# A change to a kernel

A Trainium2 kernel in raw Bass. Each change is traced through the code before it is run; then its result is given, and at the end why.

## The inputs

From the reference program:

~~~python
D_MODEL = 1024
BATCH = 1
SEQ = 128
DEPTH = 2
DEC_BATCH = 1
DEC_SEQ = 512
PAST_LEN = 128
GRID_W = 64
HEAD_DIM = 64
GQA_HEADS = 8
GQA_KV_HEADS = 2
GQA_GROUP = GQA_HEADS // GQA_KV_HEADS
GLA_HEADS = 4
GLA_DK = 64
GLA_DV = 128
GLA_RANK = 16
GLA_TAU = 16.0
GLA_CHUNK = 64
DIFF_HEADS = 4
DIFF_DV = 2 * HEAD_DIM
N_BRANCH = 3
BRANCH_W = 512
FFN_HIDDEN = ((8 * D_MODEL + 3 * 256 - 1) // (3 * 256)) * 256
ROPE_THETA = 10000.0
Q_BLOCK = 128
EPS = 1e-6
SPLIT_SIZES = (
    GQA_HEADS * HEAD_DIM, GQA_KV_HEADS * HEAD_DIM, GQA_KV_HEADS * HEAD_DIM,
    GLA_HEADS * GLA_DK, GLA_HEADS * GLA_DK, GLA_HEADS * GLA_DV, 2 * GLA_RANK, GLA_HEADS * GLA_DV,
    DIFF_HEADS * 2 * HEAD_DIM, DIFF_HEADS * 2 * HEAD_DIM, DIFF_HEADS * DIFF_DV,
    N_BRANCH * D_MODEL,
)
N_IN = sum(SPLIT_SIZES)
kernel_name = 'hybrid_diffusion_gqa_gla_diffattn_step'
~~~

The reference program's inputs, by name, type and shape:

~~~text
x_prompt: float32 [1, 128, 1024]
x_sample: float32 [1, 512, 1024]
c: float32 [1, 1024]
cache_gqa_k: float32 [1, 2, 128, 2, 64]
cache_gqa_v: float32 [1, 2, 128, 2, 64]
state_gla: float32 [1, 2, 2, 4, 64, 128]
cache_diff_k: float32 [1, 2, 128, 4, 2, 64]
cache_diff_v: float32 [1, 2, 128, 4, 128]
c_ctx: float32 [1024]
w_mod: float32 [2, 1024, 6144]
b_mod: float32 [2, 6144]
norm1: float32 [2, 1024]
norm2: float32 [2, 1024]
w_in: float32 [2, 1024, 6944]
gqa_q_norm: float32 [2, 64]
gqa_k_norm: float32 [2, 64]
gla_alpha_up: float32 [2, 2, 16, 256]
gla_alpha_bias: float32 [2, 2, 256]
gla_out_norm: float32 [2, 128]
diff_q_norm: float32 [2, 64]
diff_k_norm: float32 [2, 64]
diff_lambda: float32 [2, 4, 64]
diff_sub_norm: float32 [2, 128]
w_branch: float32 [2, 3, 512, 1024]
w_out: float32 [2, 1024, 1024]
w_ffn_in: float32 [2, 1024, 5632]
w_ffn_out: float32 [2, 2816, 1024]
~~~

## The kernel

This version passes the check below. Parts that the changes do not touch are left out, as marked.

~~~python
import math
from contextlib import ExitStack, contextmanager
import numpy as np
import concourse.bass as bass
from concourse import mybir
F32 = mybir.dt.float32
F32R = mybir.dt.float32r
I32 = mybir.dt.int32
ACT = mybir.ActivationFunctionType
ALU = mybir.AluOpType
AX = mybir.AxisListType
ds = bass.ds
P = 128
# ... lines 14 to 21 left out
POS = [0, 1, 3, 4, 2]
T = 2 * HALF
HD = 64
# ... lines 25 to 44 left out
class Signal:
    def __init__(self, sem):
        self.sem, self.base, self.local = sem, 0, 0
    def step(self, ins, by=1):
        ins.then_inc(self.sem, by)
# ... lines 50 to 76 left out
class Stages:
    def __init__(self, nc, ctx):
        self.nc, self.ctx, self.sem_sets, self.turn, self.sems = nc, ctx, ([], []), 0, {}
# ... lines 80 to 87 left out
        small = [x1 + 30720]
        def place(name, shape):
            t = at(name, shape, small[0])
            small[0] += -(-4 * int(np.prod(shape[1:])) // 32) * 32
# ... lines 92 to 95 left out
        self.mod = place("mod", [P, 48, 2])
# ... lines 97 to 190 left out
        assert small[0] + 16512 <= 229344
        self.ps = ctx.enter_context(nc.psum_tensor("ps", [P, 8, 512], F32))
    def at(self, name, shape, offset, dt=F32):
        return self.nc.alloc_sbuf_tensor_at(name, shape, dt, offset=16512 + offset)
    def sem(self, name):
        if name not in self.sems:
            pool, used = self.sem_sets[self.turn], len(self.sems) - sum(n in SOFTWARE_DMA for n in self.sems)
# ... lines 198 to 200 left out
            if len(pool) == used:
                pool.append(self.ctx.enter_context(self.nc.semaphore(f"set{self.turn}_{used}")))
# ... lines 203 to 205 left out
    def block(self):
# ... lines 207 to 209 left out
        for first in [n for n in nums if n - 1 not in nums]:
            end = next(n for n in range(first + 1, first + 257) if n not in nums)
            self.nc.gpsimd.sem_clear(range(first, end))
        self.sems, self.turn = {}, 1 - self.turn
# ... lines 214 to 217 left out
def high_part(nc, m, act, slot, loaded, used=None):
    act.wait_ge(m.sem(f"slab_loaded{slot}"), loaded)
    if used is not None:
# ... lines 221 to 238 left out
def next_low(engine, m, eng, nxt, to=None):
    eng.wait_ge(m.sem("next_high"), 1)
    engine.tensor_tensor((m.wL[:, 0, :] if to is None else to)[:, 0:nxt[0]], m.raw[:, 0, 0:nxt[0]], m.wH[:, 0, 0:nxt[0]].bitcast(F32),
# ... lines 242 to 297 left out
def mod_slab(nc, pe, m, s, loaded, bank, at=None):
    pe.wait_ge(m.sem(f"mod_loaded{s % 4}"), 16 * loaded)
    return mod_groups(nc, m, m.modw[s % 4], bank, (s % 2) * W256 if at is None else at)
# ... lines 301 to 308 left out
def turn_mod(nc, m, n, bank, at=0):
    for t in range(n):
        last = nc.tensor.matmul(m.ps[:, bank, at + 2 * t:at + 2 * t + 2], m.mrow[:, t // 4, (t % 4) * P:(t % 4 + 1) * P],
                                m.sel[:, :], start=True, stop=True)
    return last
def add_mod_bias(nc, m, L, bank, t, n, at=0):
    return nc.vector.tensor_tensor(m.mod[:, t:t + n, :],
                                   m.ps[:, bank, at:at + 2 * n].rearrange("p (t c) -> p t c", c=2),
                                   m.mb[:, L, t:t + n].unsqueeze(2).broadcast_to([P, n, 2]), ALU.add)
def affine(nc, m, dve, order, L, n):
    first = (8, 32)[n]
    done = order.step(nc.vector.tensor_scalar(m.aff[:, n, :, :], m.mod[:, first:first + KT, :], 1.0, None, ALU.add))
# ... lines 321 to 325 left out
        last = nc.tensor.matmul(m.ps[:, bank + col // 512, col % 512:col % 512 + P],
                                m.n_st[:, 5 + n:6 + n].broadcast_to([P, P]), m.cst[:, K_ID:K_ID + P],
                                start=True, stop=True)
    return last
def shift(engine, m, which, k, buf):
    for c, seg in enumerate(segments(buf)):
        ins = engine.tensor_scalar(seg, seg, m.aff[:, which, k, c:c + 1], m.mod[:, (0, 24)[which] + k, c:c + 1],
                                   ALU.mult, ALU.add)
    return ins
# ... lines 335 to 344 left out
        last = nc.tensor.matmul(m.ps[:, 2 * pair + n, 0:HALF], m.g_au[0:32, dr, hp * P:(hp + 1) * P],
                                m.lr[0:32, n * HALF:(n + 1) * HALF], start=True, stop=True)
# ... lines 347 to 375 left out
    _, _, ke, eq, ek = unit_buffers(m, u)
    b = m.g_t[u % 3]
    last = slice(CH - 1, CH) if UNITS[u][1] == 0 else slice(0, 1)
# ... lines 379 to 393 left out
    last = slice(CH - 1, CH) if UNITS[u][1] == 0 else slice(0, 1)
# ... lines 395 to 421 left out
def gla(nc, m, d, L, ahead):
# ... lines 423 to 427 left out
    with m.block() as block:
# ... lines 429 to 512 left out
        def _(pe):
# ... lines 514 to 535 left out
            def scores(a):
                hp, tt = a // TT, a % TT
                pe.wait_ge(m.sem("ke_rows"), 4)
                if a >= 1:
                    pe.wait_ge(m.sem("a_masked"), a)
                for dr in range(2):
                    qd, ki, *_ = unit_buffers(m, 2 * hp + dr)
                    for hh in range(2):
                        h = slice(64 * hh, 64 * hh + 64)
                        last = nc.tensor.matmul(m.ps[:, 6 + hh, dr * P:(dr + 1) * P], tok(ki[h, :], tt), tok(qd[h, :], tt),
                                                start=True, stop=True)
                last.then_inc(m.sem("a_done"), 1)
            def outputs(a):
# ... lines 549 to 558 left out
                for dr in range(2):
                    qd = unit_buffers(m, 2 * hp + dr)[0]
                    for turn in range(2):
                        for hh in range(2):
                            half = (hh + turn) % 2
# ... lines 564 to 585 left out
            scores(0)
# ... lines 587 to 589 left out
            for a in range(2 * TT):
                if a + 1 < 2 * TT:
                    scores(a + 1)
# ... lines 593 to 605 left out
        def _(dve):
            order = Signal(m.sem("dve_order"))
            def chain(u, part):
# ... lines 609 to 613 left out
                for n in part:
# ... lines 615 to 620 left out
                    ins = nc.vector.scalar_tensor_tensor(
                        out=g_s[:, to, :], in0=g_s[:, idx, :], scalar=m.g_dec[:, u, chunk_pos(idx):chunk_pos(idx) + 1],
                        in1=ds_at(idx), op0=ALU.mult, op1=ALU.add)
                    if n < 8:
                        order.step(ins)
                    else:
                        ins.then_inc(m.sem("state_done"), 1)
# ... lines 628 to 684 left out
def project_attention(nc, m, d, L):
    slabs = attention_slabs()
    n, begin = len(slabs), 2
    group = [sum(part for _, _, part in slabs[:s]) for s in range(n)]
# ... lines 689 to 701 left out
    def consumed(s):
        if slabs[s][2] == 0:
            return m.sem("half_done"), sum(part == 0 for _, _, part in slabs[:s + 1])
        return m.sem("tile_done"), 5 * group[s] + 5
    with m.block() as block:
        @block.sync
        def _(sp):
# ... lines 709 to 714 left out
            for s in range(4, n):
                sp.wait_ge(m.sem("low_ready"), s - 1)
                load_attention_slab(sp, m, d, L, s, m.sem(f"slab_loaded{raw_slot(s)}"))
                for j in {5: (2, 3), 6: (4, 5), 7: (6, 7)}.get(s, ()):
# ... lines 719 to 736 left out
        def _(act):
# ... lines 738 to 774 left out
            turn = 0
# ... lines 776 to 779 left out
            for s in range(begin, n):
                if begin < s < n - 1:
                    high(s + 1)
                for tt in range(TT):
# ... lines 784 to 793 left out
                    for after, buf, b, tiles, stored, _ in turns.get(s, ()):
                        if after == tt:
                            act.wait_ge(m.sem("turned"), turn + 1)
                            if stored:
                                act.wait_ge(m.sem(f"k_stored{stored - 1}"), 16)
                            nc.scalar.activation(buf[:, b, 0:tiles, :].rearrange("p t c -> p (t c)"),
                                                 m.ps[:, 6:8, :].rearrange("p b c -> p (b c)")[:, 0:tiles * P], ACT.Copy,
                                                 scale=(HD ** -0.5 if turn < 8 else 1.0)
                                                 ).then_inc(m.sem("turned_copied"), 1)
                            turn += 1
                if s in units_at and slabs[s][2]:
                    act.wait_ge(m.sem("tile_copied"), 5 * group[s] + 5)
                for q in units_at.get(s, ()):
# ... lines 807 to 809 left out
        def _(dve):
            order = Signal(m.sem("dve_order"))
            dve.sem_inc(m.sem("low_ready"), begin + 1)
            def norm(q):
# ... lines 814 to 839 left out
                for b in range(nb):
                    xb = x[:, b, :, :].rearrange("p t (g u f) -> p (t g) u f", u=2, f=16)
                    tb = m.r_t[:, b * T:(b + 1) * T].rearrange("p (g u f) -> p g u f", u=2, f=16)[:, :, ::-1, :]
                    ins = nc.vector.tensor_tensor(xb, xb, tb, ALU.add)
                    if q == 4 or b == 0:
                        done = order.step(ins)
                if q == 4:
                    dve.wait_ge(*done)
                    for h in range(2):
                        ins = nc.vector.tensor_copy(m.kv[:, 10, 0:TT, (1 - h) * HD:(2 - h) * HD],
                                                    m.kv[:, 8, 0:TT, h * HD:(h + 1) * HD])
                ins.then_inc(m.sem("normed"), 1)
# ... lines 852 to 856 left out
            for s in range(begin, n):
                if s < n - 1:
                    low(s + 1)
                if s in add_at:
                    p = add_at.index(s)
                    dve.wait_ge(m.sem("mod_turned"), p + 1)
                    add_mod_bias(nc, m, L, 5, 16 + 4 * p, 4).then_inc(m.sem("mod_added"), 1)
                for q in units_at.get(s, ()):
                    norm(q)
        @block.tensor
        def _(pe):
            turn = 0
            pe.sem_inc(m.sem("half_done"), 1)
            pe.sem_inc(m.sem("tile_done"), TT)
            def mod(j):
# ... lines 872 to 881 left out
            for s in range(begin, n):
                pe.wait_ge(m.sem("low_ready"), s + 1)
                _, cols, part = slabs[s]
                for tt in range(TT):
                    t = 5 * group[s] + tt
                    if slabs[s][2] == 0 or slabs[s][1] == W256:
                        pe.wait_ge(m.sem("tile_copied"), t - 4)
                    wh = m.wH[:, s % 2, :].rearrange("p (k c) -> p k c", c=cols)
                    wl = m.wL[:, s % 2, :].rearrange("p (k c) -> p k c", c=cols)
                    last = row_part(nc, m, wh, wl, tt, t % TT, cols, part)
                    if part:
                        last.then_inc(m.sem("tile_done"), 1)
                    elif tt == TT - 1:
                        last.then_inc(m.sem("half_done"), 1)
                    if (s, tt) in mod_at:
                        mod(mod_at[s, tt])
                    elif (s, tt) in turn_at:
                        turn_mods(turn_at.index((s, tt)))
                    for after, buf, b, tiles, _, normed in turns.get(s, ()):
                        if after == tt:
                            pe.wait_ge(m.sem("normed"), normed)
                            if tiles > TT:
                                pe.wait_ge(m.sem("caches"), 6 * 16)
                            if turn:
                                pe.wait_ge(m.sem("turned_copied"), turn)
                            for t in range(tiles):
                                to = POS[t] if turn < 4 else t
                                last = nc.tensor.transpose(m.ps[:, 6 + to // 4, (to % 4) * P:(to % 4 + 1) * P],
                                                           buf[:, b, t, :], m.cst[:, K_ID:K_ID + P])
                            last.then_inc(m.sem("turned"), 1)
                            turn += 1
KEYS = [[0, 1, 2, 3, TT], [TT, 0, 1, 2, 3]]
def attention(nc, m, d, L, nxt):
    more = L + 1 < DEPTH
    steps = []
    for qt in range(CTX):
        for j in range(4):
            steps += [("gqa", qt, j), ("diff", qt, j)]
        steps.append(("ctx gqa" if qt < 2 else "ctx diff", CTX, 2 * (qt % 2)))
    S = len(steps)
    kind_of = [kind for kind, _, _ in steps]
    e_blocks = {"gqa": 10, "diff": 5, "ctx gqa": 4, "ctx diff": 2}
    o_blocks = {"gqa": 1, "diff": 1, "ctx gqa": 2, "ctx diff": 2}
    parts_of = {"gqa": 2, "diff": 1, "ctx gqa": 1, "ctx diff": 1}
    mods = [(L, 16 + j) for j in range(4)] + ([(L + 1, j) for j in range(8)] if more else [])
    mod_at = {1 + (2 if more else 3) * j: j for j in range(len(mods))}
    turn_at = {s + 1: j // 2 for s, j in mod_at.items() if j % 2 == 1}
    chunks, of_step = [], []
    def add_chunk(first, n, o, mod, by, turn=None):
        c = len(chunks)
        chunks.append((first, n, o, mod, by, sum(x[4] == by for x in chunks) + 1, turn))
        of_step[-1].append(c)
    for s, kind in enumerate(kind_of):
        of_step.append([])
        n, o = e_blocks[kind], s - 1 if s else None
        first = 0
# ... lines 938 to 943 stand in the diff
        if s in turn_at:
            add_chunk(0, 0, None, None, "dve", turn_at[s])
    of_step.append([])
    add_chunk(0, 0, S - 1, None, "dve")
    e_count = [sum(parts_of[k] for k in kind_of[:s]) for s in range(S)]
    o_chunk = {x[2]: c for c, x in enumerate(chunks) if x[2] is not None}
    mod_chunk = {x[3]: c for c, x in enumerate(chunks) if x[3] is not None}
    turn_chunk = {x[6]: c for c, x in enumerate(chunks) if x[6] is not None}
    squares = [sum({"diff": 1, "ctx diff": 2}.get(k, 0) for k in kind_of[:s]) for s in range(S)]
    def freed(c):
        return m.sem({"act": "chunk_copied_act", "dve": "chunk_copied_dve"}[chunks[c][4]]), chunks[c][5]
    def done_of(c):
# ... lines 956 to 963 stand in the diff
        flat_set = score_set(s)
        return bass.AP(flat_set.tensor, flat_set.offset, [list(flat_set.ap[0]), [896, 2], [1, T]])
    def quad(s):
        flat_set = score_set(s)
        return bass.AP(flat_set.tensor, flat_set.offset, [list(flat_set.ap[0]), [1024, 2], [P, 2], [1, P]])
    def quad_st(s):
        kind, _, j = steps[s]
        return m.a_q[:, (0 if kind == "ctx gqa" else 2) + j // 2, :]
    with m.block() as block:
        @block.sync
        def _(sp):
            for j, (layer, slab) in enumerate(mods):
                if j >= 4:
                    sp.wait_ge(m.sem("slab_used"), j - 3)
                load_mod(sp, m, d, layer, slab)
            for j in range(2):
                next_load(sp, m, nxt, j, "slab_used", len(mods) - 3 + j)
            next_loaded(sp, m, nxt)
        @block.tensor
        def _(pe):
            def scores(s):
                kind, qt, j = steps[s]
                b = 3 * (s % 2)
                if s >= 2:
                    pe.wait_ge(m.sem("exp_done"), 2 * (s - 2) + 2)
                low, high = slice(0, 64), slice(64, 128)
                if qt < CTX:
                    if kind == "gqa":
                        qb, pos, kb = j, POS[qt], ((8, 10), (10, 8))[j // 2]
                    else:
                        qb, pos, kb = 4 + j, qt, (j, j)
                    nc.tensor.matmul(m.ps[:, b + 1, 0:P], m.rq[low, qb, pos, :], m.kv[low, kb[0], TT, :],
                                     start=True, stop=True).then_inc(m.sem("tail_scored"), 1)
                    nc.tensor.matmul(m.ps[:, b + 2, :], m.rq[high, qb, pos, :],
                                     m.kv[high, kb[1], 0:4, :].rearrange("p t c -> p (t c)"), start=True, stop=True)
                    nc.tensor.matmul(m.ps[:, b, :], m.rq[low, qb, pos, :],
                                     m.kv[low, kb[0], 0:4, :].rearrange("p t c -> p (t c)"), start=True, stop=True)
                    pe.wait_ge(m.sem("tail_scored"), sum(x[1] < CTX for x in steps[:s + 1]))
                    last = nc.tensor.matmul(m.ps[:, b + 1, 384:512], m.rq[high, qb, pos, :], m.kv[high, kb[1], TT, :],
                                            start=True, stop=True)
                else:
                    for i in range(2):
                        for half, h in enumerate((low, high)):
                            if kind == "ctx gqa":
                                qb, pos, kb = j + i, POS[CTX], ((8, 10), (10, 8))[j // 2][half]
                            else:
                                qb, pos, kb = 4 + j + i, CTX, j + i
                            last = nc.tensor.matmul(m.ps[:, b + 2 * half, i * P:(i + 1) * P], m.rq[h, qb, pos, :],
                                                    m.kv[h, kb, CTX, :], start=True, stop=True)
                last.then_inc(m.sem("scores"), 1)
            def values(s, out):
                kind, qt, j = steps[s]
                for c in of_step[s]:
                    if chunks[c][1]:
                        pe.wait_ge(*freed(c))
                eT = m.eT[:, s % 2, :, :]
                if kind == "gqa":
                    v = slice(j // 2 * HD, (j // 2 + 1) * HD)
                    for n in range(5):
                        for half in range(2):
                            last = nc.tensor.matmul(out[half * HD:(half + 1) * HD, 0:P], m.kv[:, 9, KEYS[half][n], v],
                                                    eT[:, 5 * half + n, :], start=(n == 0), stop=(n == 4))
                elif kind == "diff":
                    for n in range(5):
                        last = nc.tensor.matmul(out[:, 0:P], eT[:, n, :], m.kv[:, 4 + j, KEYS[0][n], :],
                                                start=(n == 0), stop=(n == 4))
                elif kind == "ctx gqa":
                    v = slice(j // 2 * HD, (j // 2 + 1) * HD)
                    for i in range(2):
                        for half in range(2):
                            last = nc.tensor.matmul(out[half * HD:(half + 1) * HD, i * P:(i + 1) * P], m.kv[:, 9, CTX, v],
                                                    eT[:, 2 * half + i, :], start=True, stop=True)
                else:
                    for i in range(2):
                        last = nc.tensor.matmul(out[:, i * P:(i + 1) * P], eT[:, i, :], m.kv[:, 4 + j + i, CTX, :],
                                                start=True, stop=True)
                return last
            scores(0)
            scores(1)
            for i in range(S + 2):
                if i + 2 < S:
                    scores(i + 2)
# ... lines 1046 to 1053 stand in the diff
                        for j in range(n):
                            b = first + j
                            last = nc.tensor.transpose(bank(c)[:, j * P:(j + 1) * P], m.e[:, s % 3, b * P:(b + 1) * P],
                                                       m.cst[:, K_ID:K_ID + P])
                    if o is not None:
                        last = values(o, bank(c)[:, n * P:])
                    if turn is not None:
                        pe.wait_ge(*freed(mod_chunk[2 * turn + 1]))
                        for t in range(4):
# ... lines 1063 to 1069 stand in the diff
        @block.gpsimd
        def _(pool):
            for s, (kind, qt, j) in enumerate(steps):
                if kind in ("diff", "ctx diff"):
                    for i in range(1 if kind == "diff" else 2):
                        pool.wait_ge(m.sem("o_squared"), squares[s] + i + 1)
                        o = m.rq[:, 4 + j + i, qt, :]
                        nc.gpsimd.tensor_tensor(o, o, m.subn[:, L, :], ALU.mult).then_inc(m.sem("pool_order"), 1)
        @block.scalar
        def _(act):
            def exp(s, half):
                if half == 0:
                    act.wait_ge(m.sem("maximum"), s + 1)
                    if s >= 3:
                        act.wait_ge(m.sem("chunk_done"), turned(s - 3))
                if steps[s][1] < CTX:
                    ins = nc.scalar.activation(m.e[:, s % 3, half * T:(half + 1) * T], both(s)[:, half, :], ACT.Exp,
                                               bias=m.a_st[:, s, half:half + 1], accum_out=m.a_st[:, s, 2 + half:3 + half])
                else:
                    for n in (2 * half, 2 * half + 1):
                        ins = nc.scalar.activation(m.e[:, s % 3, n * P:(n + 1) * P], quad(s)[:, n // 2, n % 2, :], ACT.Exp,
                                                   bias=quad_st(s)[:, n:n + 1], accum_out=quad_st(s)[:, 4 + n:5 + n])
                ins.then_inc(m.sem("exp_done"), 1)
            def copy(s, c):
                first, n, o, mod, by, _, _ = chunks[c]
                if mod is not None:
                    act.wait_ge(m.sem("slab_used"), mod + 1)
                    if mod >= 8:
                        act.wait_ge(m.sem("chunk_done"), done_of(turn_chunk[mod // 2 - 4]))
                    nc.scalar.activation(m.mrow[:, mod % 8 // 2, (mod % 2) * W256:(mod % 2 + 1) * W256],
                                         bank(c)[:, 0:W256], ACT.Copy).then_inc(m.sem("chunk_copied_act"), 1)
                elif by == "act":
                    act.wait_ge(m.sem("chunk_done"), done_of(c))
                    ins = nc.scalar.activation(m.eT[:, s % 2, first:first + n, :].rearrange("p t c -> p (t c)"),
                                               bank(c)[:, 0:n * P], ACT.Copy)
                    if o is not None:
                        _, qt, j = steps[o]
                        ins = nc.scalar.activation(m.rq[:, j, POS[qt], :], bank(c)[:, n * P:(n + 1) * P], ACT.Copy)
                    ins.then_inc(m.sem("chunk_copied_act"), 1)
            def square(s):
                kind, qt, j = steps[s]
                act.wait_ge(*freed(o_chunk[s]))
                for i in range(1 if kind == "diff" else 2):
                    g, n = (j + i) * TT + qt, squares[s] + i
                    if n >= 2:
                        act.wait_ge(m.sem("o_squared"), n - 1)
                    nc.scalar.activation(m.o_sq[:, n % 2, :], m.rq[:, 4 + j + i, qt, :], ACT.Square,
                                         accum_out=m.sml[:, g:g + 1]).then_inc(m.sem("o_squared"), 1)
            exp(0, 0)
            exp(0, 1)
            for i in range(S + 2):
                own = [c for c in of_step[i - 1] if chunks[c][4] == "act"] if i else []
                if i + 1 < S:
                    exp(i + 1, 0)
                for c in own[:1]:
                    copy(i - 1, c)
                if i + 1 < S:
# ... lines 1127 to 1129 left out
                if i >= 3 and kind_of[i - 3] in ("diff", "ctx diff"):
# ... lines 1131 to 1133 left out
            square(S - 1)
        @block.vector
        def _(dve):
            order = Signal(m.sem("dve_order"))
            def maximum(s):
                dve.wait_ge(m.sem("scores"), s + 1)
                if steps[s][1] < CTX:
                    ins = nc.vector.tensor_reduce(m.a_st[:, s, 0:2], both(s), AX.X, ALU.max, negate=True)
                else:
                    ins = nc.vector.tensor_reduce(quad_st(s)[:, 0:4].rearrange("p (b j) -> p b j", b=2), quad(s),
                                                  AX.X, ALU.max, negate=True)
                ins.then_inc(m.sem("maximum"), 1)
            def weigh(s):
                kind = kind_of[s]
                a = m.a_st[:, s, :]
                e = m.e[:, s % 3, :]
                if kind == "gqa":
# ... lines 1151 to 1160 left out
                    done = order.step(nc.vector.reciprocal(a[:, 4:6], a[:, 2:4]))
                    dve.wait_ge(*done)
                    done = order.step(nc.vector.scalar_tensor_tensor(out=a[:, 6:7], in0=a[:, 2:3], scalar=m.nlam[:, L, 0:1],
                                                                     in1=a[:, 5:6], op0=ALU.mult, op1=ALU.mult))
                    dve.wait_ge(*done)
                    tail_, main = slice(T, T + P), slice(T + P, 2 * T)
                    nc.vector.scalar_tensor_tensor(out=e[:, 0:512], in0=e[:, main], scalar=a[:, 6:7], in1=e[:, 0:512],
                                                   op0=ALU.mult, op1=ALU.add)
                    nc.vector.scalar_tensor_tensor(out=e[:, 512:T], in0=e[:, tail_], scalar=a[:, 6:7], in1=e[:, 512:T],
                                                   op0=ALU.mult, op1=ALU.add).then_inc(m.sem("e_ready"), 1)
                    return done
                a = quad_st(s)
                done = order.step(nc.vector.reciprocal(a[:, 8:12], a[:, 4:8]))
                dve.wait_ge(*done)
                if kind == "ctx gqa":
                    eq = e[:, 0:512].rearrange("p (n c) -> p n c", n=4)
                    nc.vector.tensor_tensor(eq, eq, a[:, 8:12].unsqueeze(2).broadcast_to([P, 4, P]), ALU.mult
                                            ).then_inc(m.sem("e_ready"), 1)
                    return done
                done = order.step(nc.vector.scalar_tensor_tensor(out=a[:, 12:14], in0=a[:, 4:6], scalar=m.nlam[:, L, 0:1],
                                                                 in1=a[:, 10:12], op0=ALU.mult, op1=ALU.mult))
                dve.wait_ge(*done)
                for j in range(2):
                    first, second = e[:, j * P:(j + 1) * P], e[:, (2 + j) * P:(3 + j) * P]
                    ins = nc.vector.scalar_tensor_tensor(out=first, in0=second, scalar=a[:, 12 + j:13 + j], in1=first,
                                                         op0=ALU.mult, op1=ALU.add)
                ins.then_inc(m.sem("e_ready"), 1)
                return done
            def out(s, src):
                kind, qt, j = steps[s]
                if kind == "gqa":
                    return nc.vector.tensor_copy(m.rq[:, j, POS[qt], :], src[:, 0:P])
                if kind == "diff":
                    return nc.vector.tensor_scalar(m.rq[:, 4 + j, qt, :], src[:, 0:P], m.a_st[:, s, 4:5], None, ALU.mult)
                src = src[:, 0:2 * P].rearrange("p (j c) -> p j c", j=2)
                if kind == "ctx gqa":
                    return nc.vector.tensor_copy(m.rq[:, j:j + 2, POS[CTX], :], src)
                inv = quad_st(s)[:, 8:10].unsqueeze(2).broadcast_to([P, 2, P])
                return nc.vector.tensor_tensor(m.rq[:, 4 + j:6 + j, CTX, :], src, inv, ALU.mult)
            maximum(0)
            maximum(1)
            for i in range(S + 2):
                if i < S:
                    weigh(i)
                if i + 2 < S:
                    maximum(i + 2)
                s = i - 1
                for c in of_step[s] if i else ():
                    first, n, o, mod, by, _, turn = chunks[c]
                    if by == "dve":
# ... lines 1211 to 1217 stand in the diff
                        if o is not None:
                            ins = out(o, bank(c)[:, n * P:])
                        ins.then_inc(m.sem("chunk_copied_dve"), 1)
                if i == (36 if more else 30):
                    next_low(nc.vector, m, dve, nxt)
            dve.wait_ge(*freed(max(turn_chunk.values())))
            order.step(affine(nc, m, dve, order, L, 1))
            if more:
                order.step(affine(nc, m, dve, order, L + 1, 0))
def add_gated(nc, m, k, gate_col, pair, signal):
    x = m.xT[:, ds(k, 1), :].rearrange("p a t -> p (a t)")
    src = psum_segments(m.ps, pair)
    for c, seg in enumerate(segments(x)):
        g = m.mod[:, ds(k + gate_col, 1), c:c + 1].rearrange("p a b -> p (a b)")
        ins = nc.vector.scalar_tensor_tensor(out=seg, in0=src[c], scalar=g, in1=seg, op0=ALU.mult, op1=ALU.add)
    ins.then_inc(signal, 1)
def slab_tile(nc, m, n, c, cols, nk, aH, aL, pair, k):
    wh = m.slot_high[n % 3][:, 0:nk * cols].rearrange("p (k c) -> p k c", k=nk)
    wl = m.slot_low[n % 3][:, 0:nk * cols].rearrange("p (k c) -> p k c", k=nk)
    for q, (w, a) in enumerate(((wl, aH), (wh, aL), (wh, aH))):
        for h in range(2):
            last = nc.tensor.matmul(m.ps[:, 2 * pair + h, 0:HALF], w[:, k, c * P:(c + 1) * P],
                                    a[:, k, h * HALF:(h + 1) * HALF],
                                    start=(k == 0 and q == 0), stop=(k == nk - 1 and q == 2))
    return last
OUT, IN, SEVEN, BACK, COLS, ROWS = "w_out", "w_ffn_in", "w_ffn_in by seven", "w_ffn_out", "w_in columns", "w_in rows"
def gla_slabs():
    return [(COLS, C_LQ, KT, 0), (COLS, C_LR, KT, 4), (COLS, C_LK, KT, 2),
            (ROWS, C_LV, 4, 0), (ROWS, C_LV, 4, 1), (ROWS, C_LGO, 4, 2), (ROWS, C_LGO, 4, 3)]
def z_after(slab):
    kind, c0, _, part = slab
    if kind == COLS and c0 == C_LK:
        return (0, 1)
    return (2, 3) if kind == ROWS and part == 1 else ()
def number_tiles(slabs, norms):
    tiles, z_tiles, norm_tile, bank, t, pair = [], [], [], {}, 0, 0
    for n, slab in enumerate(slabs):
        if n in norms:
            norm_tile.append(t)
            bank[t] = 2 * pair
            t, pair = t + 1, pair + 1
        if slab[0] == ROWS and slab[3] % 2:
            tiles.append(tiles[-1])
            t += TT
        else:
            tiles.append(list(range(t, t + tile_count(slab))))
            if slab[0] == ROWS:
                for c in range(TT):
                    bank[t + c] = 2 * pair + c
                pair += 3
# ... lines 1268 to 1271 left out
        z_tiles.append(list(range(t, t + len(z_after(slab)))))
# ... lines 1273 to 1275 left out
    before = {}
    for x in bank:
        old = [y for y in bank if bank[y] // 2 == bank[x] // 2 - 4]
        before[x] = max(old) if old else None
    return tiles, z_tiles, norm_tile, t, {x: bank[x] % 8 for x in bank}, before
def slabs_ahead(slabs):
    ahead, split = [], 1
    for n, slab in enumerate(slabs):
        first = list(range(split, min(n + 2, len(slabs))))
# ... lines 1285 to 1287 left out
        ahead.append((first, second))
    return ahead
def tile_count(slab):
    kind, _, _, s = slab
    return {COLS: 1 if s == 4 else 2, ROWS: TT}[kind]
def slab_size(slab):
    kind, _, nk, _ = slab
    return nk * (512 if kind == ROWS else W256)
def load_slab(sp, m, d, L, n, slab, sem):
    kind, f0, nk, s = slab
# ... lines 1298 to 1304 left out
def loads_of(slabs):
    at_load, per_slot = [], [0, 0, 0]
    for n, slab in enumerate(slabs):
        per_slot[n % 3] += 16
        at_load.append(per_slot[n % 3])
# ... lines 1310 to 1341 left out
    kind, _, _, s = slab
# ... lines 1343 to 1350 left out
def pool_gates(nc, m, pool):
    for first in (0, 2):
        for u in (first, first + 1):
            gate_subtract(nc, m, pool, u)
        for u in (first, first + 1):
            gate_to_end(nc, m, pool, u)
        for u in (first, first + 1):
            gate_scale(nc, m, pool, u)
def head(nc, m, d):
# ... lines 1360 to 1363 left out
    tiles, z_tiles, _, _, bank, before = number_tiles(slabs, {})
    lr_copied = tiles[1][0] + 1
    with m.block() as block:
        @block.sync
        def _(sp):
            def mod(q):
# ... lines 1370 to 1375 left out
            for q in range(2):
                mod(q)
            load_slab(sp, m, d, 0, 0, slabs[0], m.sem("slab_loaded0"))
            for q in range(2, 8):
                mod(q)
# ... lines 1381 to 1399 left out
        def _(pool):
            small = m.sem("small_params")
# ... lines 1402 to 1404 left out
            for L in range(DEPTH):
                pool.dma_start(m.lp[:, L, :], d["diff_lambda"][L:L + 1, :, :].rearrange("a b c -> (a b c)").
                               partition_broadcast(P)).then_inc(small, 16)
                pool.dma_start(m.nlam[:, L, 0:2], d["const_lam"][L:L + 1, :].rearrange("a c -> (a c)").
                               partition_broadcast(P)).then_inc(small, 16)
                for n, name in enumerate(("gqa_q_norm", "diff_q_norm", "gqa_k_norm", "diff_k_norm")):
                    pool.dma_start(m.gains[:, L, n, :], d[name][L:L + 1, :].rearrange("a c -> (a c)").
                                   partition_broadcast(P)).then_inc(small, 16)
                pool.dma_start(m.subn[:, L, :], d["diff_sub_norm"][L:L + 1, :].rearrange("a c -> (a c)").
                               partition_broadcast(P)).then_inc(small, 16)
# ... lines 1415 to 1418 left out
        def _(act):
# ... lines 1420 to 1446 left out
            for p in range(4):
# ... lines 1448 to 1451 left out
                for c, seg in enumerate(segments(odd)):
                    ins = nc.scalar.activation(seg, seg, ACT.Identity, scale=m.aff[:, 0, 2 * p + 1, c:c + 1],
                                               bias=m.mod[:, 2 * p + 1, c:c + 1])
                ins.then_inc(m.sem("shifted_act"), 1)
# ... lines 1456 to 1483 left out
        def _(dve):
# ... lines 1485 to 1506 left out
            for p in range(4):
                dve.wait_ge(m.sem("mod_turned"), p + 1)
                for part in range(2):
                    t = 8 * part + 2 * p
                    src = m.ps[:, 6 + p % 2, 4 * part:4 * part + 4].rearrange("p (t c) -> p t c", c=2)
                    done = order.step(nc.vector.tensor_tensor(
                        m.mod[:, t:t + 2, :], src, m.mb[:, 0, t:t + 2].unsqueeze(2).broadcast_to([P, 2, 2]), ALU.add))
                dve.wait_ge(*done)
                a = m.aff[:, 0, 2 * p:2 * p + 2, :]
                done = order.step(nc.vector.tensor_scalar(a, m.mod[:, 8 + 2 * p:10 + 2 * p, :], 1.0, None, ALU.add))
# ... lines 1517 to 1558 left out
        def _(pe):
# ... lines 1560 to 1581 left out
            def mod(p):
# ... lines 1583 to 1589 left out
            def turn(p):
# ... lines 1591 to 1602 left out
            mod(0)
            turn(0)
            mod(1)
            turn(1)
# ... lines 1607 to 1609 left out
            mod(2)
            turn(2)
            dense(1)
            mod(3)
            turn(3)
            dense(2)
            dense(3)
            for n in range(1, N):
                pe.wait_ge(m.sem("w_low"), n + 1)
                for c, t in enumerate(tiles[n]):
                    if before[t] is not None:
# ... lines 1621 to 1645 left out
    kind, f0, nk, s = slab
# ... lines 1647 to 1654 left out
    elif kind in (IN, SEVEN):
# ... lines 1656 to 1664 left out
    kind, _, nk, _ = slab
# ... lines 1666 to 1671 left out
class TailPlan:
    def __init__(self, slabs, norms, turned_slabs=()):
        self.events, self.banks, self.waits, self.z = [], {}, {}, []
        self.blocks, self.first, self.first_block, self.last_block = [], [], {}, {}
        self.at_load, per_slot = [], [0, 0]
        self.x_freed, self.freed = {}, {}
        ev = pair = freed = copied = 0
        last = {}
# ... lines 1680 to 1682 left out
        def turns(*ks):
            nonlocal pair
            for k in ks:
                take(("turn", k), [2 * pair % 8, 2 * pair % 8 + 1])
                free(("turn", k), "turn_copied", k + 1)
# ... lines 1688 to 1691 left out
        def block(n, what, half, key):
            self.first_block.setdefault(n, len(self.blocks))
            self.last_block[n] = len(self.blocks)
            self.blocks.append((n, what, half, key))
        for n, slab in enumerate(slabs):
            kind, f0, nk, s = slab
            begins, ends = kind == SEVEN and slabs[n - 1][0] != SEVEN, kind == BACK and s == 0
            if n in norms:
                freed += 1
                take(("norm", norms[n]), [2 * pair % 8, 2 * pair % 8 + 1])
                free(("norm", norms[n]), "tile_freed", freed)
                pair += 1
            per_slot[n % 2] += 32 if kind in (IN, SEVEN) else 16
            self.at_load.append(per_slot[n % 2])
            tiles = {ROWS: TT, COLS: 1 if s == 4 else 2}.get(kind, 2)
            if kind == SEVEN:
# ... lines 1708 to 1713 left out
                if not begins:
                    freed += 2
                    self.freed[n - 1, "P4"], self.freed[n - 1, "P3"] = freed - 1, freed
                    b = self.banks[n - 1, 0]
                    last[b[0]], last[b[2]] = ("tile_freed", freed - 1), ("tile_freed", freed)
                freed += 1
                self.freed[n, "P2"] = freed
                last[self.banks[n, 0][1]] = ("tile_freed", freed)
# ... lines 1722 to 1734 left out
            else:
                here = [(n, c) for c in range(tiles)]
                if ends:
                    here = [(n - 1, "P4"), (n - 1, "P3")] + here
                    freed += 2
                    self.freed[n - 1, "P4"], self.freed[n - 1, "P3"] = freed - 1, freed
                for c in range(tiles):
# ... lines 1742 to 1750 left out
                    elif kind == IN:
                        free((n, c), "tile_freed", freed + 2)
                    else:
                        free((n, c), "tile_freed", freed + c + 1)
                        self.x_freed[n, c] = freed + c + 1
                freed += 0 if kind == COLS else 2
                if ends:
                    b = self.banks[n - 1, 0]
                    last[b[0]], last[b[2]] = ("tile_freed", freed - 3), ("tile_freed", freed - 2)
# ... lines 1760 to 1772 left out
            self.events.append({key: ev + i for i, key in enumerate(here)})
# ... lines 1774 to 1776 left out
            self.z.append([])
            for u in z_after(slab):
# ... lines 1779 to 1781 left out
                self.z[n].append((u, ev, copied, pair % 4))
# ... lines 1783 to 1787 left out
    def due(self, slabs, lead_of_products):
        at, ready = {}, -1
        for b in range(6, len(self.blocks)):
            lead = lead_of_products if slabs[self.blocks[b][0]][0] == SEVEN else 8
            ready = max(ready, self.blocks[b - lead][3]) if b >= lead else -1
            at.setdefault(ready, []).append(b)
# ... lines 1794 to 1798 left out
def tail(nc, m, d, L):
# ... lines 1800 to 1813 left out
    for n, slab in enumerate(slabs):
        if slab[0] in (IN, SEVEN):
# ... lines 1816 to 1823 left out
        n, what, half, _ = plan.blocks[b]
# ... lines 1825 to 1832 left out
        n, what, _, _ = plan.blocks[b]
# ... lines 1834 to 1836 left out
    with m.block() as block:
# ... lines 1838 to 1868 left out
        def _(pool):
            order = Signal(m.sem("pool_order"))
            def norm(j):
                x, freed = m.xT, x_freed[j]
                pool.wait_ge(m.sem("tile_freed"), freed[0])
                order.step(nc.gpsimd.tensor_tensor(m.n_sq[:, 0, :], x[:, 0, :], x[:, 0, :], ALU.mult))
                for k in range(1, KT - 1):
                    pool.wait_ge(m.sem("tile_freed"), freed[k])
# ... lines 1877 to 1879 left out
                    ins = nc.gpsimd.tensor_tensor(m.n_sq[:, 0, :], m.n_sq[:, 0, :], m.n_sq[:, 1, :], ALU.add)
                    if k < KT - 2:
                        order.step(ins)
                    else:
                        ins.then_inc(m.sem("squares_summed"), 1)
# ... lines 1885 to 1895 left out
        def _(act):
            def highs(event):
                for b in plan.highs_at.get(event, ()):
# ... lines 1899 to 1907 left out
            def norm(j, which):
# ... lines 1909 to 1921 left out
                for k in range(KT):
                    if k in on_act:
                        act.wait_ge(m.sem("x_normed"), KT * j + k + 1)
                        for c, seg in enumerate(segments(n_x(j, k))):
                            ins = nc.scalar.activation(seg, seg, ACT.Identity, scale=m.aff[:, which, k, c:c + 1],
                                                       bias=m.mod[:, (0, 24)[which] + k, c:c + 1])
                        ins.then_inc(m.sem("shifted_act"), 1)
# ... lines 1929 to 1953 left out
            def copy_turned(k):
                act.wait_ge(m.sem("turned"), k + 1)
                b = plan.banks["turn", k][0]
# ... lines 1957 to 2028 left out
        def _(dve):
            order = Signal(m.sem("dve_order"))
            def lows(event):
                sums(event)
                for b in plan.lows_at.get(event, ()):
# ... lines 2034 to 2039 left out
            def sums(event):
                for b in plan.sums_at.get(event, ()):
# ... lines 2042 to 2093 left out
            def add_a(n, h):
# ... lines 2095 to 2101 left out
                freed = plan.freed[n, what]
                nc.vector.tensor_tensor(m.f_a[:, f % 2, h * HALF:(h + 1) * HALF], m.f_q[:, f % 2, :] if h else m.f_p[:, :],
                                        product(n, what), ALU.add).then_inc(m.sem("tile_freed"), 1)
                dve.wait_ge(m.sem("tile_freed"), freed)
# ... lines 2106 to 2127 left out
            for n, slab in enumerate(slabs):
# ... lines 2129 to 2154 left out
                elif kind == IN:
                    f = f_of[n]
                    if f == 0:
                        dve.wait_ge(m.sem("mod_turned"), 1)
                        add_mod_bias(nc, m, L, plan.banks["norm", 0][1], 40, 8, 264).then_inc(m.sem("mod_added"), 1)
# ... lines 2160 to 2214 left out
        def _(pe):
# ... lines 2216 to 2218 left out
            def half_tile(n, c, half, aH, aL, ks=None):
# ... lines 2220 to 2224 left out
                for kk in range(nk // 2) if ks is None else ks:
# ... lines 2226 to 2273 left out
            def product(n, what):
# ... lines 2275 to 2290 left out
                first = what in ("P1", "P2", "P5")
                for k in range(4):
                    for q, (w, a) in enumerate(((wl, aH), (wh, aL), (wh, aH))):
                        last = nc.tensor.matmul(m.ps[:, plan.banks[n, 0][BANK[what]], 0:HALF], w[:, k, :], a[:, k, :],
                                                start=(first and k == 0 and q == 0), stop=(k == 3 and q == 2),
                                                skip_group_check=True)
                last.then_inc(m.sem("tile_done"), 1)
            def turn(k):
                pe.wait_ge(m.sem("tile_freed"), plan.x_freed[N - 4 + k // 2, k % 2])
                wait_free(("turn", k))
                b = plan.banks["turn", k][0]
# ... lines 2302 to 2306 left out
            for n, slab in enumerate(slabs):
# ... lines 2308 to 2340 left out
                else:
                    aH, aL = (m.gH, m.gL) if kind == BACK else (m.hH, m.hL)
                    for c in range(len(plan.events[n])):
# ... lines 2344 to 2349 left out
                        if n in turned_slabs:
                            for k in range(0 if s == 1 and c == 0 else 2 * s + c - 1, 2 * s + c):
                                turn(k)
                    if n == N - 1 and not more:
                        turn(KT - 1)
# ... lines 2355 to 2361 left out
class MergePlan:
    def __init__(self):
# ... lines 2364 to 2368 left out
        def block(key, event):
            self.at[key] = len(self.blocks)
            self.blocks.append((key, event))
# ... lines 2372 to 2393 left out
    def due(self, lead):
        at, ready = {}, -1
        for b in range(4, len(self.blocks)):
            ready = max(ready, self.blocks[b - lead][1]) if b >= 8 else -1
            at.setdefault(ready, []).append(b)
# ... lines 2399 to 2401 left out
def merge(nc, m, d, L, nxt):
# ... lines 2403 to 2406 left out
    first = seven[0]
# ... lines 2408 to 2442 left out
    with m.block() as block:
# ... lines 2444 to 2475 left out
        def _(act):
            def highs(event):
                for b in plan.highs_at.get(event, ()):
# ... lines 2479 to 2508 left out
            for g in plan.gates:
                s = g - PLAIN_GATES
                for what in ((0, 1, "b0", "b1") if s < 0 else plan.order(g)):
# ... lines 2512 to 2546 left out
                    elif g == first and what == "P6":
# ... lines 2548 to 2551 left out
        def _(dve):
            order = Signal(m.sem("dve_order"))
            def lows(event):
                sums(event)
                for b in plan.lows_at.get(event, ()):
# ... lines 2557 to 2559 left out
            def sums(event):
                for b in plan.sums_at.get(event, ()):
# ... lines 2562 to 2584 left out
            def turned_low(t):
                dve.wait_ge(m.sem("turned_high"), t + 1)
                high = m.oH[:, t % 4, :].bitcast(F32)
                if t < 4:
                    ins = nc.vector.tensor_tensor(m.oL[:, t, :], m.rq[:, t, :, :].rearrange("p t c -> p (t c)"), high,
                                                  ALU.subtract)
                else:
                    b = 4 + 2 * (t % 2)
                    ins = nc.vector.tensor_tensor(halves(m.oL[:, t % 4, :]), m.ps[:, b:b + 2, 0:HALF], halves(high),
                                                  ALU.subtract)
                ins.then_inc(m.sem("turned_low"), 1)
# ... lines 2596 to 2637 left out
            for g in plan.gates:
                s = g - PLAIN_GATES
                for what in ((0, 1, "b0", "b1") if s < 0 else plan.order(g)):
# ... lines 2641 to 2678 left out
                    elif g == first and what == "P5":
# ... lines 2680 to 2691 left out
        def _(pe):
            def turn(t):
# ... lines 2694 to 2730 left out
            def product(g, what):
                s = g - PLAIN_GATES
                weights = split((g, what))
                if g == first and what in ("P6", "P5", "P7", "P4"):
# ... lines 2735 to 2762 left out
            for g in plan.gates:
# ... lines 2764 to 2775 left out
                for what in plan.order(g):
# ... lines 2777 to 2781 left out
                    if g % 4 == 0 and what in ("P1", "P2", "P6", "P5"):
                        turn(g + ("P1", "P2", "P6", "P5").index(what))
# ... lines 2784 to 2855 left out
~~~

## The check

Each version is built for the chip and then run in the instruction-level simulator with its race detector on. The run must end, and the outputs must be finite and agree with the reference within bounds. A version can fail by a data race, a semaphore race, a deadlock, NaN or inf, wrong values, a read of memory that it has not written, or a refusal by the build. The simulator fills memory that was never written with NaN and refuses most reads of bytes that still belong to an earlier tile.

## Change 1, to the kernel above

~~~diff
--- before.py
+++ after.py
@@ -938,6 +938,9 @@
         while n - first > 4 or (n - first == 4 and o is not None):
             add_chunk(first, 4, None, None, "act")
             first += 4
+        if kind == "gqa" and o is not None:
+            add_chunk(first, n - first, None, None, "dve")
+            first = n
         add_chunk(first, n - first, o, None, "act" if kind == "diff" and s and kind_of[s - 1] == "gqa" else "dve")
         if s in mod_at:
             add_chunk(0, 0, None, mod_at[s], "act")
@@ -956,8 +959,17 @@
         return sum(x[3] is None for x in chunks[:c + 1])
     def turned(s):
         return done_of(max(c for c in of_step[s] if chunks[c][1]))
+    places, before_it = [], []
+    in_place = {}
+    for c, (_, n, o, mod, _, _, turn) in enumerate(chunks):
+        small = mod is None and turn is None and n + (o_blocks[kind_of[o]] if o is not None else 0) <= 2
+        nth = sum(kind == small for kind, _ in places)
+        places.append((small, nth % 2))
+        before_it.append(in_place.get(places[c]))
+        in_place[places[c]] = c
     def bank(c):
-        return m.ps[:, 6 + c % 2, :]
+        small, i = places[c]
+        return m.ps[:, (1, 4)[i], P:3 * P] if small else m.ps[:, 6 + i, :]
     def score_set(s):
         return m.ps[:, 3 * (s % 2):3 * (s % 2) + 3, :].rearrange("p b c -> p (b c)")
     def both(s):
@@ -1046,8 +1058,8 @@
                 s = i - 1
                 for c in of_step[s] if i else ():
                     first, n, o, mod, _, _, turn = chunks[c]
-                    if c >= 2:
-                        pe.wait_ge(*freed(c - 2))
+                    if before_it[c] is not None:
+                        pe.wait_ge(*freed(before_it[c]))
                     if n:
                         parts = parts_of[kind_of[s]]
                         pe.wait_ge(m.sem("e_ready"), e_count[s] + min(parts, (first + n + 4) // 5))
@@ -1063,7 +1075,7 @@
                             last = nc.tensor.matmul(bank(c)[:, 2 * t:2 * t + 2], m.mrow[:, turn % 4, t * P:(t + 1) * P],
                                                     m.sel[:, :], start=True, stop=True)
                     if mod is not None:
-                        last = mod_slab(nc, pe, m, mod, mod // 4 + 1, 6 + c % 2, 0)
+                        last = mod_slab(nc, pe, m, mod, mod // 4 + 1, 6 + places[c][1], 0)
                         last.then_inc(m.sem("slab_used"), 1)
                     else:
                         last.then_inc(m.sem("chunk_done"), 1)
@@ -1211,7 +1223,7 @@
                         dve.wait_ge(m.sem("chunk_done"), done_of(c))
                         if turn is not None:
                             layer, slab = mods[2 * turn]
-                            ins = add_mod_bias(nc, m, layer, 6 + c % 2, 2 * slab, 4)
+                            ins = add_mod_bias(nc, m, layer, 6 + places[c][1], 2 * slab, 4)
                         if n:
                             ins = nc.vector.tensor_copy(m.eT[:, s % 2, first:first + n, :].rearrange("p t c -> p (t c)"),
                                                         bank(c)[:, 0:n * P])
~~~

### Trace

1. The hunks.
- Hunk 1: a "gqa" step with `o` not None gains a "dve" chunk for its last blocks; the closing chunk keeps only `o`. Touches `chunks`, the counts of `chunk_done` and `chunk_copied_dve`.
- Hunk 2: adds `places`, `before_it`; `bank(c)` becomes `m.ps[:, 1 or 4, P:3*P]` for small chunks, bank `6 + i` otherwise.
- Hunk 3: the PE wait `freed(c - 2)` becomes `freed(before_it[c])`.
- Hunk 4: `mod_slab` bank becomes `6 + places[c][1]`.
- Hunk 5: `add_mod_bias` bank likewise.

2. Constants. `CTX`, `T`, `TT` are left out. `POS` has five entries, and `weigh` splits `e[:, 512:T]` against `slice(T, T + P)`, so T = 640, TT = 5. With CTX = 4 there are 9 steps per `qt`, so S = 36, which fits `i == 36` inside `range(S + 2)`. Steps 0 to 8: gqa and diff alternate four times, then "ctx gqa".

3. Chunks by hand, as (first, n, o, by).
- Step 0, gqa, o None: c0 (0,4,act), c1 (4,4,act), c2 (8,2,None,dve). c2 is small, as 2 <= 2; nth 0, bank 1.
- Step 1, diff, o = 0: c3 (0,4,act), c4 (4,1,o=0,act): 1 + 1 = 2, small, nth 1, bank 4. c5 is mod chunk 0, large.
- Step 2, gqa, o = 1: c6, c7 large; new c8 (8,2,None,dve), small, nth 2, bank 1; c9 (10,0,o=1,dve), small, nth 3, bank 4.
- Step 3, diff: c10 large, c11 (4,1,o=2,act), small, nth 4, bank 1.
- Step 8, ctx gqa, n = 4, o = 7: (0,4,act), then (4,0,o=7,dve), small.
- Step 9, gqa, o = 8: (8,2,None,dve), then (10,0,o=8,dve) with `o_blocks` 2, small.
- Step 26, ctx diff, n = 2, o = 25: 2 + 1 = 3, large.
- Last: (0,0,o=35), 0 + 2, small.

4. Does each small chunk fit 256 columns? c4 writes the transpose at `0:P` and `values` at `bank(c)[:, P:]`, `out[:, 0:P]`. The ctx output takes `0:2P` with n = 0. All fit. TensorE writes PSUM, ACT and DVE read it, as before, and each column read is written by the same chunk before `chunk_done`.

5. Do the small regions overlap score bytes? Set 0 is banks 0 to 2, flat. `both` covers 0..639 and 896..1535, that is bank 0, bank 1 columns 0:128, bank 1 columns 384:512, bank 2. `quad` covers 0..255 and 1024..1279, banks 0 and 2. Columns 128:384 of bank 1 lie between; bank 4 is the same for set 1. No byte overlaps.

6. Counts. `done_of`, `turned`, `freed` and `o_chunk` are computed from `chunks`. For c8, `n` = 2: the PE waits `e_ready` at `e_count + min(2, 14 // 5)`, transposes, increments `chunk_done`; the DVE copies and increments `chunk_copied_dve`. For c9, `n` = 0 and `o` = 1: `last = values(...)`, `ins = out(...)`. `turned(2)` takes c8, the last chunk with n > 0. `values(2)` waits `freed` of c6, c7, c8. The counts agree.

7. Reuse of a place. `before_it[8]` = 2, `before_it[9]` = 4, `before_it[11]` = 8. Large chunks alternate: c0 bank 6, c1 bank 7, c3 bank 6, c5 bank 7, c6 bank 6. `mod_slab` and `add_mod_bias` use `6 + places[c][1]`, which equals `bank(c)` because mod and turn chunks are never small. Each overwrite waits for the copy out of the same place, so banks 6 and 7 stay ordered.

8. Written-bits. `values` for gqa accumulates five matmuls in bank 1 or 4 with `start=(n == 0)`. No score matmul stands between them in PE order. The two halves write partitions 0:64 and 64:128, different quadrants. The group stays intact.

9. Waits lost with `freed(c - 2)`: are `m.eT` and `m.e` still covered? The copy of c6 into `eT[:, 0, 0:4]` waits `chunk_done` of c6, an increment on a PE instruction after `values(0)` in c4, which reads that slot. The copy of c8 likewise. `exp(s)` still waits `turned(s - 3)`. These close.

10. Deadlock? Every PE wait on `freed` names an earlier chunk. The DVE handles c8 then c9 after `weigh(3)` and `maximum(5)`; `scores(5)` is issued before the chunks of step 2 and waits `exp_done` 8, from `exp(3, 1)`. ACT issues `exp(3, ·)` at i = 2, needing `maximum` 4 and `turned(0)`, both earlier. No cycle appears.

11. Bank sharing. The Trainium skill, "PSUM — Partial Sum Buffer", states that two engines in one bank and quadrant at once raise a collision, even on disjoint columns and even read against read, so guarding must be by bank. Banks 1 and 4 now hold scores and small chunks on all 128 partitions. Which waits separate the users?

12. PE trip i = 1: `scores(3)` waits `exp_done >= 4` and writes bank 4; then chunks of step 0. c2 transposes into bank 1 columns 128:384, with waits `before_it` None and `e_ready >= 2`. Bank 1 holds the scores of step 2, issued at i = 0.
- DVE order: `weigh(0)`, `maximum(2)`, `weigh(1)`, `maximum(3)`, copy of c2. `e_ready` 2 comes from `weigh(0)`, so `maximum(2)`, which reads `both(2)` in bank 1, follows it with no tie to c2.
- ACT: `exp(2, 0)` and `exp(2, 1)` read bank 1 at i = 1, waiting only `maximum >= 3`. The PE's waits up to c2 are `exp_done >= 4`, steps 0 and 1 only.
Nothing orders the c2 write against the DVE and ACT reads of bank 1.

13. The reverse direction. At i = 2 the PE issues `scores(4)`, writing bank 1 columns 0:128 and 384:512 after `exp_done >= 6` alone. The DVE copy of c2 reads bank 1 after `chunk_done` 3. `exp(2)` depends on `maximum(2)`, which precedes that copy, so `exp_done` 6 says nothing of it. The copy is also unordered against `exp(2)` on ACT: two readers in one bank.

14. Bank 4. c4 is written at PE trip i = 2; bank 4 holds step 3's scores, read by `exp(3, ·)` at ACT's i = 2. The PE has waited `exp_done >= 6`, while step 3 ends at 8. Unordered. Middle trip: c11 is written to bank 1 at i = 4, after `scores(6)` wrote it, while `maximum(6)` reads it with no wait from the PE. At the end the ctx scores of step 35 avoid banks 1 and 4, but the conflicts recur in the steps before. Lines 1127 to 1129 are left out; they are ACT code and add no wait to the PE or DVE streams.

15. Weighing. Shapes, counts, written-bits and banks 6 and 7 close, and no operand gives the build a printed reason to refuse. Bytes are disjoint, so the values would be right if banks were ignored. The missing order between engines within banks 1 and 4 is structural and holds on every schedule, first at c2 against `maximum(2)` and `exp(2)`. The forecast is a PSUM bank conflict reported as a data race.

Verdict before the run: it fails with a data race (chance of passing: 14 in 100).

### Result

The version failed with a data race.

~~~text
PsumBankConflict: PSUM bank conflict (core 0): PE WRITE(ps) and the earlier DVE READ(ps) both use PSUM bank 1, partitions 0-31, and nothing orders them: the earlier instruction is DVE instruction #236 and engine PE is only synchronized with DVE instructions through #235.
Prior Instruction I-4712 : DVE TensorReduce wait:S[set1_8]>=3 out=[dt.float32@a_st_137_set+14:[[252, 128], [1, 2]]] in=[dt.float32@ps_set:[[4096, 128], [896, 2], [1, 640]]] op=AluOpType.max axis=AxisListType.X negate=True  update:S[set1_16]++1
Current Instruction I-3167 :  PE Matmult wait:S[set1_10]>=2 out=[dt.float32@ps_set+640:[[4096, 128], [1, 128]]] in=[dt.float32@cst_55_set:[[264, 128], [1, 128]], dt.float32@e_135_set+1024:[[3840, 128], [1, 128]]] start_tensor_calc=True stop_tensor_calc=True is_transpose=True tile_size=(128, 128) tile_position=(0, 0) 
~~~

## Trying a fix

Step 12 found this: PE's c2 transpose, at ps+640 (bank 1, column 128) after e_ready 2, meets maximum(2), the TensorReduce waiting for scores 3, DVE #236. PE reaches only #235. Steps 13 and 14 name the reverse direction and bank 4, mended too.

~~~diff
--- before.py
+++ after.py
@@ -964,5 +964,5 @@
     for c, (_, n, o, mod, _, _, turn) in enumerate(chunks):
         small = mod is None and turn is None and n + (o_blocks[kind_of[o]] if o is not None else 0) <= 2
-        nth = sum(kind == small for kind, _ in places)
+        nth = next(s for s, own in enumerate(of_step) if c in own) if small else sum(not kind for kind, _ in places)
         places.append((small, nth % 2))
         before_it.append(in_place.get(places[c]))
@@ -999,4 +999,8 @@
                 if s >= 2:
                     pe.wait_ge(m.sem("exp_done"), 2 * (s - 2) + 2)
+                if s >= 4:
+                    for c in of_step[s - 4]:
+                        if places[c][0]:
+                            pe.wait_ge(*freed(c))
                 low, high = slice(0, 64), slice(64, 128)
                 if qt < CTX:
@@ -1061,4 +1065,6 @@
                     if before_it[c] is not None:
                         pe.wait_ge(*freed(before_it[c]))
+                    if places[c][0]:
+                        pe.wait_ge(m.sem("exp_done"), 2 * min(s + 2, S - 1) + 2)
                     if n:
                         parts = parts_of[kind_of[s]]
~~~

Small chunks of step s take the bank of scores(s + 2), after exp_done for that step, hence after its maximum; scores(s + 4) waits for their copies. before_it orders c9 after c8. The new risk is a deadlock: exp(s + 2, 1) likely follows only the first ACT copy, in left-out lines 1127 to 1129, and that chunk precedes every small one. The step and chunk order closes, so a pass is likely. Chance of passing: 86 in 100.

The patched version passed the check.

The pass confirms that the added waits order banks 1 and 4 without a deadlock in this check; no hunk was run alone, and the patched version was not run on a chip. The patch cures the fault and keeps the small places. It gives up an overlap: c9 now waits for the copy of c8. For step 34 it waits `exp_done` 72 where bank 1 needs 70. The forecast guessed at left-out ACT lines.

## Why change 1 failed

The deciding rule, which the Trainium skill gives in "PSUM — Partial Sum Buffer", is order by bank and quadrant, whatever the columns. It adds that colliding readers mostly get wrong data, so a chip is harmed whenever the two overlap. Before the change `m.ps[:, 6 + c % 2, :]` kept chunks in banks 6 and 7, apart from the scores in banks 0 to 5, and `freed(c - 2)` ordered their reuse.

The trace in hindsight. Step 12 decided it, and it holds: it named the pair in the message. Step 2 wrongly lists `T` among the left-out names: `T = 2 * HALF` is printed, and only `HALF` is left out. It inferred T = 640, TT = 5 and CTX = 4 from printed uses; the message's `[1, 640]` confirms T. Step 12 placed both `e_ready` increments in the left-out gqa part of `weigh(0)`; #235 before #236 fits that. Steps 10, 12 and 14 placed the second `exp` of a step in left-out ACT lines; the reported pair does not depend on that. The further conflicts in steps 12 to 14 (`exp(2)`, `scores(4)`, bank 4) were not reported one by one; the patched version adds waits for each of them.

To carry over. When a change packs new matmul or transpose outputs into unused columns of a PSUM bank that already holds live data, list every engine that touches that bank and quadrant and check that waits, direct or through other instructions, order each pair of accesses by different engines; disjoint columns do not separate them.
